# A change to a kernel

A Trainium2 kernel in raw Bass. Each change is traced through the code before it is run; then its result is given, and at the end why.

## The inputs

From the reference program:

~~~python
D_MODEL = 1024
BATCH = 1
SEQ = 256
DEPTH = 1
DEC_BATCH = 1
DEC_SEQ = 64
PAST_LEN = 128
CHUNK = 64
A_HEADS = 8
A_DK = 128
A_DV = 128
D_A = A_HEADS * A_DK
D_B = D_MODEL // 2
CONV_K = 31
N_EXPERTS = 16
N_GROUPS = 4
EXP_PER_GROUP = N_EXPERTS // N_GROUPS
TOP_K = 2
D_FF = D_MODEL
MASK_SCORE = -1.0e4
N_IN = 4 * D_A + 2 * D_B + 2 * D_MODEL
SPLITS = [D_A, 2 * D_A, 3 * D_A, 4 * D_A, 4 * D_A + D_B, 4 * D_A + 2 * D_B,
          4 * D_A + 2 * D_B + D_MODEL]
DN_ALPHA = (2 * DEPTH) ** 0.25
DN_BETA = (8 * DEPTH) ** -0.25
LN_EPS = 1e-5
kernel_name = "hgrn2_conformer_gated_moe_stream_step"
_drawn_inputs = setup_inputs
def setup_inputs(seed: int = 0) -> dict:
    key = jax.random.key(seed)
    ks = jax.random.split(key, 32)
    n = lambda i, s: jax.random.normal(ks[i], s, jnp.float32)
    return {
        "x_prompt": n(0, (BATCH, SEQ, D_MODEL)),
        "x_sample": n(1, (DEC_BATCH, DEC_SEQ, D_MODEL)),
        "state_hgrn": 0.3 * n(2, (DEPTH, DEC_BATCH, A_HEADS, A_DK, A_DV)),
        "state_conv": 0.5 * n(3, (DEPTH, DEC_BATCH, CONV_K - 1, D_B)),
        "ln_in_g": 1.0 + 0.05 * n(4, (D_MODEL,)),
        "ln_in_b": 0.05 * n(5, (D_MODEL,)),
        "w_in": n(6, (DEPTH, D_MODEL, N_IN)) * D_MODEL ** -0.5,
        "lb_logits": 0.5 * n(7, (DEPTH, D_A)),
        "hg_norm_g": 1.0 + 0.05 * n(8, (DEPTH, A_DV)),
        "w_o_a": n(9, (DEPTH, D_A, D_MODEL)) * (D_A ** -0.5 * DN_BETA),
        "conv_w": n(10, (DEPTH, CONV_K, D_B)) * CONV_K ** -0.5,
        "conv_b": 0.02 * n(11, (DEPTH, D_B)),
        "cn_g": 1.0 + 0.05 * n(12, (DEPTH, D_B)),
        "cn_b": 0.05 * n(13, (DEPTH, D_B)),
        "w_o_b": n(14, (DEPTH, D_B, D_MODEL)) * (D_B ** -0.5 * DN_BETA),
        "w_out": n(15, (DEPTH, D_MODEL, D_MODEL)) * (D_MODEL ** -0.5 * DN_BETA),
        "ln1_g": 1.0 + 0.05 * n(16, (DEPTH, D_MODEL)),
        "ln1_b": 0.05 * n(17, (DEPTH, D_MODEL)),
        "w_router": n(18, (D_MODEL, N_EXPERTS)) * D_MODEL ** -0.5,
        "router_bias": 0.01 * n(19, (N_EXPERTS,)),
        "w_gate_e": n(20, (DEPTH, N_EXPERTS, D_MODEL, D_FF)) * D_MODEL ** -0.5,
        "w_up_e": n(21, (DEPTH, N_EXPERTS, D_MODEL, D_FF)) * D_MODEL ** -0.5,
        "w_down_e": n(22, (DEPTH, N_EXPERTS, D_FF, D_MODEL)) * (D_FF ** -0.5 * DN_BETA),
        "ln2_g": 1.0 + 0.05 * n(23, (DEPTH, D_MODEL)),
        "ln2_b": 0.05 * n(24, (DEPTH, D_MODEL)),
    }
def setup_inputs(seed=0):
    import zlib
    import numpy as np
    out = dict(_drawn_inputs(seed))
    spreads = {}
    factors = {'state_hgrn': 6.875, 'hg_norm_g': 4.051, 'conv_b': 4.279, 'cn_g': 4.054, 'cn_b': 3.331}
    for name, (base, spread) in spreads.items():
        noise = np.random.default_rng([zlib.crc32(name.encode()), seed]).standard_normal(out[name].shape)
        drawn = base * np.exp(spread * noise) if base else spread * noise
        out[name] = __import__('jax').numpy.asarray(drawn.astype(out[name].dtype))
    for name, factor in factors.items():
        out[name] = (out[name] * factor).astype(out[name].dtype)
    return out
~~~

## The kernel

This version passes the check below. Parts that the changes do not touch are left out, as marked.

~~~python
from contextlib import ExitStack
import concourse.bass as bass
from concourse import mybir
F32 = mybir.dt.float32
F32R = mybir.dt.float32r
BF16 = mybir.dt.bfloat16
I32 = mybir.dt.int32
ALU = mybir.AluOpType
ACT = mybir.ActivationFunctionType
AX_X = mybir.AxisListType.X
P = 128
D = 1024
KT = D // P
SEQ, DEC = 256, 64
T = SEQ + DEC
HEADS = 8
DB = 512
CT = DB // P
TAPS = 31
HALO = TAPS - 1
UW = HALO + SEQ + HALO + DEC
CW = UW - HALO
NE = 16
# ... lines 24 to 34 left out
TILES = [(0, 128), (128, 128), (256, 64)]
LV = [64, 32, 16, 8, 4, 2, 1]
BLK = 64
LW = 7 * BLK
LEVEL_BANKS = [4, 5, 2]
NG = 12
# ... lines 41 to 46 left out
def shape_constants():
# ... lines 48 to 51 left out
    for t0, _ in TILES:
# ... lines 53 to 57 left out
    s, t = np.arange(P)[:, None] % BLK, np.arange(BLK)[None, :]
    m = [(s // (2 * h) == t // (2 * h)) & (s % (2 * h) < h) & (t % (2 * h) >= h) for h in LV[1:]]
# ... lines 60 to 67 stand in the diff
OB_BANKS = [3, 4, 0, 1]
class Chain:
    def __init__(self, eng, sem, per=0):
        self.eng, self.sem, self.per, self.base, self.n = eng, sem, per, 0, 0
    def turn(self, i):
        self.base, self.n = (i * self.per if self.per else 0), 0
    def __call__(self, ins):
        self.n += 1
        ins.then_inc(self.sem, 1)
        self.eng.wait_ge(self.sem, self.base + self.n)
    def end(self):
        assert self.n == self.per, (self.n, self.per)
def signal(eng, ins, sem, value):
    ins.then_inc(sem, 1)
    eng.wait_ge(sem, value)
def build(nc, a, o):
    with ExitStack() as ctx:
        def sb(name, shape, dt=F32):
            return ctx.enter_context(nc.sbuf_tensor(name, shape, dt))
        def sem(name):
            return ctx.enter_context(nc.semaphore(name))
# ... lines 89 to 95 stand in the diff
        y_out = ring[:, 0].rearrange("p b k n -> p (b k n)")[:, 0:3 * D].rearrange("p (t n) -> p t n", t=3)
        wslot = ring[:, :, :, :, :].rearrange("p g b k n -> p (g b k n)").rearrange("p (g n) -> p g n", g=SLOTS)
        slots = ring[:, RING - 1].rearrange("p b k n -> p b (k n)")
# ... lines 99 to 101 left out
        xT = sb("xT", [P, KT, T])
# ... lines 103 to 114 left out
        stats = sb("stats", [P, 3, 2, 6])
        mv = sb("mv", [P, 3, 2])
        rstd3 = sb("rstd3", [P, 3])
        shift0 = sb("shift0", [P, 1])
# ... lines 119 to 124 stand in the diff
            out, at = [], first
            for n in sizes:
                out.append(ar[:, at:at + n])
                at += n
            assert at <= AR, at
            return out
        ident = cst[:, 0:P]
# ... lines 132 to 136 left out
        x0f, _, maskf = carve(0, 3 * D, 2 * D + DB + P, LW)
        x0 = x0f.rearrange("p (t n) -> p t n", t=3)
        ucf, sgu_f, acc, alI = carve(9100, CT * UW, 2 * T, CW, P)
        uc = ucf.rearrange("p (b n) -> p b n", b=CT)
        sgu = sgu_f.rearrange("p (b n) -> p b n", b=2)
        (hq, hk, hV, he, hw, hls, hb, heb, hqeb, hkde, hkT, hAM, hAS, hSA, hosq, hrs, hebl, _, hSst, hSo) = carve(
            0, 2 * T, 2 * T, 384, T, T, T, T, T, T, T, 384, 3 * LW, 384, P, T, T, 4, 892, 2 * P, 2 * P)
# ... lines 144 to 147 left out
        mTf, sgbf, _, t12f, cnf, csq = carve(0, KT * T, KT * T, 2 * T, 2 * T, CT * T, CT * CW)
        gb1f, ncv = carve(7680, 2 * D, 2 * DB)
        crs = acc
        mT = mTf.rearrange("p (k n) -> p k n", k=KT)
        sgb = sgbf.rearrange("p (k n) -> p k n", k=KT)
        sgl = carve(2 * KT * T, KT * T)[0].rearrange("p (k n) -> p k n", k=KT)
        t12 = t12f.rearrange("p (b n) -> p b n", b=2)
# ... lines 155 to 160 stand in the diff
        x1T = xT
        b2, yaccf, wrt, rb, L16, S16, Z16, M16, N16, O1, O2, GT16, PS6, G3, G4, rt, cur, cnt, cnti, eXT0, ehs, eh, ehT, eos, ePm, eGm, eGT = carve(
            0, D, 3 * D, KT * NE, NE, *[48] * 8, 72, 24, 24, 144, 12, 20, 4, KT * P, D, D, KT * P, D, 384, 384, 384)
        yacc = yaccf.rearrange("p (t n) -> p t n", t=3)
        eXT = [v.rearrange("p (k n) -> p k n", k=KT) for v in (eXT0, xT[:, :, :].rearrange("p k n -> p (k n)")[:, 0:KT * P])]
        ehT = ehT.rearrange("p (k n) -> p k n", k=KT)
        ePm, eGm, eGT = (v.rearrange("p (t n) -> p t n", t=3) for v in (ePm, eGm, eGT))
        wrt = wrt.rearrange("p (k n) -> p k n", k=KT)
        L16, S16, Z16, M16, N16, O1, O2, GT16 = (v.rearrange("p (t n) -> p t n", t=3) for v in (L16, S16, Z16, M16, N16, O1, O2, GT16))
# ... lines 170 to 175 left out
        const_in, ident_in, mask_in, params_in = (sem(n) for n in ("const_in", "ident_in", "mask_in", "params_in"))
        wf_in, wq_in = sem("wf_in"), sem("wq_in")
        x_in = [sem(f"x_in{t}") for t in range(3)]
        setup_done, dve_step, act_step = sem("setup_done"), sem("dve_step"), sem("act_step")
        var0, rstd0, x0_mid, x0_ready, x0T_done = (sem(n) for n in ("var0", "rstd0", "x0_mid", "x0_ready", "x0T_done"))
        params_ready = sem("params_ready")
        wu_in = [sem(f"wu_in{c}") for c in range(CT)]
        u_done, sgu_ready, u_ready, conv_done, conv_step = (sem(n) for n in ("u_done", "sgu_ready", "u_ready", "conv_done", "conv_step"))
        xh_ready, xl_ready, whi_ready, wlo_ready, uhi_ready, ulo_ready, thi_ready, tlo_ready = (
            sem(n) for n in ("xh_ready", "xl_ready", "whi_ready", "wlo_ready", "uhi_ready", "ulo_ready", "thi_ready", "tlo_ready"))
        wg_in = [sem(f"wg_in{b}") for b in range(2)]
        wb_in = sem("wb_in")
        yb_done, mb_ready = sem("yb_done"), sem("mb_ready")
        wh_in = [sem(f"wh_in{b}") for b in range(2)]
        st_in = [sem(f"st_in{b}") for b in range(2)]
# ... lines 191 to 193 left out
        h = {n: sem(n) for n in names.split()}
        tailT_done, tail_stored = sem("tailT_done"), sem("tail_stored")
        cmean_done, cdiff_ready, csq_ready, cvar_done, crs_ready, cz_ready, cn_ready = (
            sem(n) for n in ("cmean_done", "cdiff_ready", "csq_ready", "cvar_done", "crs_ready", "cz_ready", "cn_ready"))
        wt_in = [sem(f"wt_in{j}") for j in range(4)]
        t_done, sgt_ready, og_ready, oa_done, m_ready = sem("t_done"), sem("sgt_ready"), sem("og_ready"), sem("oa_done"), sem("m_ready")
# ... lines 200 to 205 stand in the diff
        group_in = [sem(f"group_in{g}") for g in range(SLOTS)]
        names = ("group_used pick_ready gpick_ready eXT_done eXT_a eXT_b eGT_done eGT_sb silu_ready eh_ready ehT_done ehT_a ehT_b "
                 "eos_ready y_done y_added pick_step")
        e = {n: sem(n) for n in names.split()}
        var2, rstd2, y_ready, y_stored = (sem(n) for n in ("var2", "rstd2", "y_ready", "y_stored"))
        w_in_c, w_oa_c, w_out_k = a["w_in"], a["w_o_a"], a["w_out"]
# ... lines 212 to 214 left out
        def flat(v):
            return v.rearrange("p k n -> p (k n)")
        su = ring[:, 3].rearrange("p b k n -> p (b k n)").rearrange("p (c s k n) -> p c s k n", c=CT, s=2, k=KT)
        def parts(tensor, first, n):
            v = tensor[:, first:first + n]
            return v.bitcast(F32), v
        rf = ring[:, :, :, :, :].rearrange("p g b k n -> p (g b k n)")
        SLOT, PC = 8 * D, D
        xhF, xh = parts(split_x, 0, KT * T)
        _, xl = parts(split_x, KT * T, KT * T)
        whF, wh = parts(split_w, 0, 3 * PC)
        _, wl = parts(split_w, 3 * PC, 3 * PC)
# ... lines 227 to 229 left out
        u_hi = [[(piece(whF, q), piece(wh, q)) for q in range(2)], t_hi[0]]
        u_lo = [[(None, piece(wl, q)) for q in range(2)], t_lo[0]]
# ... lines 232 to 238 stand in the diff
        XT_D = {int(c[1]): j + 1 for j, c in enumerate(X_COPIES) if c[0] == "T"}
        XL = {int(c[1]): j + 1 for j, c in enumerate(X_COPIES) if c[0] == "L"}
# ... lines 241 to 246 left out
        def bcast(v, n):
            return v.rearrange("(o n) -> o n", o=1).to_broadcast([P, n])
        @block.sync
        def _(sp):
# ... lines 251 to 253 left out
            sp.dma_start(ident, a["consts"][:, 0:P]).then_inc(ident_in, 16)
            def cols(first, c):
                return column(w_in_c, first // P + c)
            def load_u(c):
                sp.dma_start(flat(su[:, c, 0]), cols(UA0, c)).then_inc(wu_in[c], 16)
                sp.dma_start(flat(su[:, c, 1]), cols(UB0, c)).then_inc(wu_in[c], 16)
            def load_head(i, b):
                c = 2 * i + b
                for s, first in ((0, F0), (1, Q0), (3, V0)):
                    sp.dma_start(flat(sh[:, b, s]), cols(first, c)).then_inc(wh_in[b], 16)
            def load_state(i, b):
                sp.dma_start(hSst[:, b, :], a["state_hgrn"][0, 0, bass.ds(2 * i + b, 1)].rearrange("o p n -> (o p) n")).then_inc(st_in[b], 16)
            def load_pair(b, tiles):
                for s, c in enumerate(tiles):
                    sp.dma_start(flat(stl[:, b, 8 * s:8 * s + 8]), column(w_in_c, c)).then_inc(wg_in[b], 16)
# ... lines 269 to 273 left out
            sp.dma_start(flat(sh[:, 0, 3]), cols(V0, 0)).then_inc(wh_in[0], 16)
# ... lines 275 to 300 left out
                load_pair(p - 2, (G0 // P + 2 * p, G0 // P + 2 * p + 1))
            with sp.Fori(2, NG // 2) as i:
# ... lines 303 to 309 stand in the diff
                load_oa(3 + 2 * b)
            for b in range(2):
# ... lines 312 to 314 left out
            sp.dma_start(gb1[:, 0, :], bcast(a["ln1_g"][0], D)).then_inc(gb1_in, 16)
            sp.dma_start(gb1[:, 1, :], bcast(a["ln1_b"][0], D)).then_inc(gb1_in, 16)
            sp.wait_ge(cn_ready, 8)
            sp.dma_start(g2, bcast(a["ln2_g"][0], D)).then_inc(gb2_in, 16)
            experts = [a[n] for n in ("w_gate_e", "w_up_e", "w_down_e")]
# ... lines 320 to 338 stand in the diff
                sp.wait_ge(e["group_used"], g - SLOTS + 1)
                load_group(0, g)
            with sp.Fori(1, PAIRS // 2 - 1) as i:
                for g in range(2 * PARTS):
                    sp.wait_ge(e["group_used"], 2 * PARTS * i + g - SLOTS + 1)
                    load_group(i, g)
            end_i = PAIRS // 2 - 1
            for g in range(2 * PARTS):
                sp.wait_ge(e["group_used"], 2 * PARTS * end_i + g - SLOTS + 1)
# ... lines 348 to 353 left out
            with sp.If(more != 0):
                sp.wait_ge(y_ready, 3)
                with sp.Fori(1, ROUNDS) as r:
                    with sp.Fori(0, PAIRS // 2) as i:
                        for g in range(2 * PARTS):
                            sp.wait_ge(e["group_used"], PARTS * PAIRS * r + 2 * PARTS * i + g - SLOTS + 1)
# ... lines 360 to 363 left out
            for t, (t0, c) in enumerate(TILES):
                sp.wait_ge(y_ready, t + 1)
                dst = o["y_prompt"][0, t0:t0 + c] if t < 2 else o["y_sample"][0]
                sp.dma_start(dst, y_out[0:c, t, :]).then_inc(y_stored, 16)
            sp.wait_ge(y_stored, 48)
        @block.tensor
# ... lines 370 to 386 stand in the diff
                pe.wait_ge(ready, value)
                for k in range(KT):
                    last = pe.transpose(ps[:, k, t0:t0 + n], x0[0:n, t, k * P:(k + 1) * P], ident[0:n, 0:n])
# ... lines 390 to 421 left out
            def value_tile(b, t):
                t0, n = TILES[t]
# ... lines 424 to 433 left out
            def levels(i, b, first):
# ... lines 435 to 440 left out
                for t, (t0, n) in enumerate(TILES):
                    bank = LEVEL_BANKS[t]
# ... lines 443 to 568 left out
            pe.wait_ge(sgt_ready, 2 * NG)
# ... lines 570 to 587 left out
            for d in range(KT):
                if d == 2 or d == 3:
                    pe.wait_ge(m_ready, d + 3)
                if d >= 4:
                    pe.wait_ge(mb_ready, d - 3)
# ... lines 593 to 625 stand in the diff
            mm(ps[:, 0, 0:3 * NE], tri, rt[:, 1].rearrange("p t n -> p (t n)"), True, False)
            mm(ps[:, 0, NE:3 * NE], ones, rt[:, 1, 0:1, :].to_broadcast([P, 2, NE]), False, False)
            mm(ps[:, 0, 2 * NE:3 * NE], ones, rt[:, 1, 1, :], False, True).then_inc(pos_done, 1)
# ... lines 629 to 632 left out
            def both(bank, lhs, g):
                for kk in range(2):
                    k = 2 * (g % 4) + kk
                    for hf in range(2):
                        for m in range(2):
                            last = mm(ps[64 * m:64 * m + 64, bank + hf, :], lhs[:, k, 64 * m:64 * m + 64], wring[:, g % SLOTS, m, kk, hf * 512:hf * 512 + 512],
                                      k == 0, k == KT - 1)
                return last
            def group(g, i):
                pe.wait_ge(group_in[g % SLOTS], 16 * (2 * PARTS // SLOTS) * i + 16 * (g // SLOTS) + 16)
            def gather(n, b, y_used):
                pe.wait_ge(e["pick_ready"], n + 1)
                if y_used is not None:
                    pe.wait_ge(e["y_added"], y_used)
                for k in range(KT):
                    for t in range(3):
                        last = mm(ps[:, 4 + k // 4, (k % 4) * P:(k % 4) * P + P], x1[:, t, k * P:k * P + P], ePm[:, t, :], t == 0, t == 2)
                    if k % 4 == 3:
                        last.then_inc(e["eXT_done"], 1)
# ... lines 652 to 660 stand in the diff
                for g in range(PARTS * b + 4, PARTS * b + 8):
                    group(g, i)
                    both(2, eXT[b], g).then_inc(e["group_used"], 1)
# ... lines 664 to 672 left out
            def down(n, i, b):
                pe.wait_ge(e["ehT_a"], n + 1)
                pe.wait_ge(e["ehT_b"], n + 1)
                for g in range(PARTS * b + 8, PARTS * b + 12):
                    group(g, i)
                    both(6, ehT, g).then_inc(e["group_used"], 1)
            def scatter(n, late=0):
                pe.wait_ge(e["eos_ready"], n + 1 + 3 * late)
                pe.wait_ge(e["eGT_sb"], n + 1)
                for t, (_, c) in enumerate(TILES):
                    for hf in range(2):
# ... lines 684 to 686 left out
                        mm(ps[0:c, 4 + j % 2, :], eGT[:, t, 0:c], eos[:, hf * 512:hf * 512 + 512], True, True).then_inc(e["y_done"], 1)
            def last_down(i, b, c):
# ... lines 689 to 696 left out
                last.then_inc(e["group_used"], 1)
            def last_scatter(c):
                pe.wait_ge(e["eos_ready"], PAIRS + c)
                if c >= 2:
                    pe.wait_ge(e["y_added"], 6 * (PAIRS - 1) + 3 * c - 3)
                for t, (_, n) in enumerate(TILES):
# ... lines 703 to 710 stand in the diff
                    gather(n + 1, 1 - b, None if begin else 6 * n)
                hidden_T(n)
                if end:
# ... lines 714 to 722 left out
                    last_down(i, b, 3)
                    last_scatter(2)
# ... lines 725 to 732 stand in the diff
                expert_pair(i, 0)
                expert_pair(i, 1)
# ... lines 735 to 751 left out
        def _(act):
            step = Chain(act, act_step)
# ... lines 754 to 769 stand in the diff
                n = 2 * i + b
                if first:
# ... lines 772 to 785 left out
            def t_high(i, b, q, first=False):
                n = 2 * i + b
                act.wait_ge(wg_in[b], i * 32 + 32)
                if not first:
                    act.wait_ge(t_done, 2 * n - 3 + q)
# ... lines 791 to 957 left out
            def out_gates(i, b, q):
                n = 2 * i + b
                act.wait_ge(t_done, 2 * n + q + 1)
                signal(act, act.activation(sgl[:, 2 * n + q, :], ps[:, GATE_BANKS[2 * b + q], 0:T], ACT.Silu), sgt_ready, 2 * n + q + 1)
            def gates(i, b, q):
                n = 2 * i + b
                act.wait_ge(t_done, 2 * n + q + 1)
# ... lines 965 to 975 left out
            for b in range(2):
# ... lines 977 to 985 stand in the diff
            act.preload_act_table_set("silu_and_others")
            act.wait_ge(cz_ready, 1)
# ... lines 988 to 1012 stand in the diff
            def hidden_copy(n):
                act.wait_ge(e["ehT_done"], n + 1)
                signal(act, act.activation(ehT[:, 0:4, :], ps[:, 0, :].rearrange("p (k n) -> p k n", k=4), ACT.Copy), e["ehT_a"], n + 1)
                act.wait_ge(e["eGT_done"], n + 1)
                signal(act, act.activation(eGT[:, :, :].rearrange("p t n -> p (t n)")[:, 0:T], ps[:, 2, 0:T], ACT.Copy), e["eGT_sb"], n + 1)
            def down_copy(n, late=0):
                act.wait_ge(e["group_used"], PARTS * n + 12)
                signal(act, act.activation(eos, ps[:, 6:8, :].rearrange("p b n -> p (b n)"), ACT.Copy), e["eos_ready"], n + 1 + 3 * late)
            def last_copy(c):
                act.wait_ge(e["group_used"], PARTS * (PAIRS - 1) + 9 + c)
# ... lines 1023 to 1034 left out
            def late_pair(i, b):
                n = 2 * i + b
                gather_copy(n, b)
# ... lines 1038 to 1044 stand in the diff
            expert_pair(PAIRS // 2 - 1, 0)
            expert_pair(PAIRS // 2 - 1, 1, end=True)
# ... lines 1047 to 1060 left out
        def _(pool):
# ... lines 1062 to 1115 left out
        def _(dve):
# ... lines 1117 to 1122 left out
            def norm_stats(halves, t, n, ch):
                for hf in range(2):
                    ch(dve.bn_stats(stats[0:n, t, hf, :], halves[hf]))
            def norm_gain(dst, src, t, n, g, ch):
                ch(dve.scalar_tensor_tensor(dst, src, mv[0:n, t, 0:1], g, ALU.subtract, ALU.mult))
            def norm_offset(dst, t, n, b, rstd, ready, before=0):
                dve.wait_ge(rstd, before + t + 1)
                signal(dve, dve.scalar_tensor_tensor(dst, dst, rstd3[0:n, t:t + 1], b, ALU.mult, ALU.add), ready, before + t + 1)
# ... lines 1131 to 1368 left out
                    step(ins)
            signal(dve, ins, cz_ready, 1)
# ... lines 1371 to 1399 stand in the diff
                return v.rearrange("p (t o) -> p t o", o=1).to_broadcast(w3)
# ... lines 1401 to 1408 left out
            dve.wait_ge(router_in, 32)
# ... lines 1410 to 1455 left out
            def picks(n, p):
                pk.turn(n)
                pk(dve.tensor_copy(cur, rt[:, 0:3:2, :, bass.ds(2 * p, 2)]))
                signal(dve, dve.tensor_tensor(pm4, slots_wide, slot_of(cur[:, 0]), ALU.is_equal), e["pick_ready"], n + 1)
                pk.end()
            def gate_picks(n, used=None):
                if used is not None:
# ... lines 1463 to 1470 stand in the diff
                signal(dve, dve.tensor_tensor(eh, ehs, ps[:, 2:4, :].rearrange("p b n -> p (b n)"), ALU.mult), e["eh_ready"], n + 1)
# ... lines 1472 to 1500 left out
            dve.wait_ge(yacc_ready, 3)
# ... lines 1502 to 1508 stand in the diff
                expert_pair(i, 0)
# ... lines 1510 to 1542 left out
            with dve.If(more != 0):
                with dve.Fori(1, ROUNDS) as r:
                    dve.tensor_scalar(rt[:, 0], rt[:, 0], float(-CAP), None, ALU.add).then_inc(h["round"], 1)
# ... lines 1546 to 1555 left out
_INS = ["x_prompt", "x_sample", "state_hgrn", "state_conv", "ln_in_g", "ln_in_b", "w_in", "lb_logits", "hg_norm_g", "w_o_a",
# ... lines 1557 to 1560 left out
def kernel(**inputs):
# ... lines 1562 to 1566 left out
    given = {n: _np.ascontiguousarray(inputs[n]) for n in _INS}
    given["consts"], given["masks"] = shape_constants()
# ... lines 1569 to 1575 stand in the diff
    small = {n: given.pop(n) for n in _SMALL}
    rows = _np.concatenate([small["conv_w"][0], small["conv_b"], small["cn_g"], small["cn_b"], small["state_conv"][0, 0]], 0)
    given["params"] = _np.ascontiguousarray(_np.concatenate([
# ... lines 1579 to 1588 left out
~~~

## The check

Each version is built for the chip and then run in the instruction-level simulator with its race detector on. The run must end, and the outputs must be finite and agree with the reference within bounds. A version can fail by a data race, a semaphore race, a deadlock, NaN or inf, wrong values, a read of memory that it has not written, or a refusal by the build. The simulator fills memory that was never written with NaN and refuses most reads of bytes that still belong to an earlier tile.

## Change 1, to the kernel above

~~~diff
--- before.py
+++ after.py
@@ -60,8 +60,9 @@
     m.append(s == t)
     return c, np.stack(m, 1).reshape(P, LW).astype(np.float32)
 X_COPIES = ("T1", "T3", "L0", "L1", "T6", "L2", "L3", "L4", "L5", "L6", "L7")
-X1_BANKS = [6, 7, 0, 1, 2, 3]
-LOGIT_BANKS = [6, 7, 0]
+ORDER = [2, 0, 1]
+X1_BANKS = [6, 7, 4, 5, 0, 1]
+LOGIT_BANKS = [6, 7, 4]
 U_BANKS = [(0, 1), (2, 3), (5, 7), (1, 3)]
 GATE_BANKS = [4, 6, 7, 3]
 OA_BANKS = [0, 1, 2, 5]
@@ -89,7 +90,7 @@
         with ExitStack() as early:
             x_at, w_at = 8 * D, 16 * D
             split_t, split_x, _, split_w = (early.enter_context(nc.sbuf_tensor(name, [P, n], F32R)) for name, n in (
-                ("split_t", x_at), ("split_x", 2 * KT * T), ("split_gap", w_at - x_at - 2 * KT * T), ("split_w", 6 * D)))
+                ("split_t", x_at), ("split_x", 2 * KT * T), ("split_gap", w_at - x_at - 2 * KT * T), ("split_w", 8 * D)))
         ring = sb("ring", [P, RING, 2, 4, D])
         wring = ring[:, :, :, :, :].rearrange("p g b k n -> p (g b k n)").rearrange("p (g m k n) -> p g m k n", g=SLOTS, m=2, k=2)
         QN = D // 4
@@ -119,6 +120,8 @@
         one1 = sb("one1", [P, 1])
         eps1 = sb("eps1", [P, 1])
         AR = 11950
+        with ExitStack() as early:
+            mix_lo = early.enter_context(nc.sbuf_tensor("mix_lo", [P, KT * T], F32R))
         ar = sb("ar", [P, AR])
         ps = ctx.enter_context(nc.psum_tensor("ps", [P, 8, 512], F32))
         def carve(first, *sizes):
@@ -155,6 +158,7 @@
         cn = cnf.rearrange("p (c n) -> p c n", c=CT)
         csq = csq.rearrange("p (c n) -> p c n", c=CT)
         ncv = ncv.rearrange("p (s n) -> p s n", s=2)
+        moved = carve(10760, 512)[0]
         gb1 = gb1f.rearrange("p (g n) -> p g n", g=2)
         x1 = mid[:, 0:3 * D].rearrange("p (t n) -> p t n", t=3)
         g2 = mid[:, 3 * D:4 * D]
@@ -200,6 +204,8 @@
         wo_in = sem("wo_in")
         gb1_in, gb2_in, router_in = (sem(n) for n in ("gb1_in", "gb2_in", "router_in"))
         mix_done, var1, rstd1, x1_ready, x1T_done, x1T_sb = (sem(n) for n in ("mix_done", "var1", "rstd1", "x1_ready", "x1T_done", "x1T_sb"))
+        wo_high, wo_low, mix_high, mix_low_ready, mix_halves, half_moved = (
+            sem(n) for n in ("wo_high", "wo_low", "mix_high", "mix_low_ready", "mix_halves", "half_moved"))
         yacc_ready = sem("yacc_ready")
         logit_done, lmax_ready, lexp_ready, chosen, pos_done, routed = (
             sem(n) for n in ("logit_done", "lmax_ready", "lexp_ready", "chosen", "pos_done", "routed"))
@@ -232,7 +238,13 @@
         xhk, xhkF, xlk = (v.rearrange("p (k n) -> p k n", k=KT) for v in (xh, xhF, xl))
         sh = slots[:, :, :].rearrange("p b (s k n) -> p b s k n", s=4, k=KT)
         stl = slots[:, :, 0:24 * P].rearrange("p b (k n) -> p b k n", n=P)
-        so = ring[:, 2].rearrange("p b k n -> p (b k) n")
+        so = ring[:, 2].rearrange("p b k n -> p (b k n)")
+        soH = split_t[:, 0:8 * D].bitcast(F32)
+        so_hi, so_lo = (v[:, 0:8 * D].rearrange("p (h k n) -> p h k n", h=2, k=KT) for v in (split_t, split_w))
+        mhF, mh = (v.rearrange("p (k n) -> p k n", k=KT) for v in parts(split_x, 0, KT * T))
+        so_k = so.rearrange("p (h k n) -> p h k n", h=2, k=KT)
+        soH_k = soH.rearrange("p (h k n) -> p h k n", h=2, k=KT)
+        ml = mix_lo[:, :].rearrange("p (k n) -> p k n", k=KT)
         sob = [rf[:, at:at + D] for at in (*[SLOT + 2 * KT * T + k * D for k in range(3)], 3 * SLOT + 3 * D)]
         xp = a["x_prompt"][0].rearrange("(t p) n -> t p n", p=P)
         xs = a["x_sample"][0]
@@ -303,7 +315,7 @@
                 for b in range(2):
                     sp.wait_ge(tlo_ready, 4 * i + 2 * b - 2)
                     load_pair(b, (2 * i + b - 4 + GA0 // P, 2 * i + b - 4 + GB0 // P))
-            sp.dma_start(flat(so), w_out_k).then_inc(wo_in, 16)
+            sp.dma_start(so, w_out_k).then_inc(wo_in, 16)
             for b in range(2):
                 sp.wait_ge(tlo_ready, 2 * NG - 2 + 2 * b)
                 load_oa(2 + 2 * b)
@@ -320,19 +332,18 @@
             def load_group(i, g):
                 src = experts[g % PARTS // 4]
                 sp.dma_start(wslot[:, g % SLOTS, :], column(src, 4 * (2 * i + g // PARTS) + g % 4)).then_inc(group_in[g % SLOTS], 16)
-            sp.wait_ge(t_done, 2 * NG)
-            load_group(0, 0)
-            load_group(0, 1)
-            sp.wait_ge(yb_done, 8)
-            load_group(0, 2)
+            sp.wait_ge(mb_ready, 8)
+            sp.dma_start(wrt, a["w_router"].rearrange("(k p) n -> p k n", p=P)).then_inc(router_in, 16)
+            sp.dma_start(rb, bcast(a["router_bias"], NE)).then_inc(router_in, 16)
             load_group(0, 3)
             load_group(0, 6)
             load_group(0, 7)
-            sp.wait_ge(mb_ready, 8)
-            sp.dma_start(wrt, a["w_router"].rearrange("(k p) n -> p k n", p=P)).then_inc(router_in, 16)
-            sp.dma_start(rb, bcast(a["router_bias"], NE)).then_inc(router_in, 16)
             sp.wait_ge(mix_done, 3)
+            load_group(0, 0)
             load_group(0, 4)
+            sp.wait_ge(mix_done, 4)
+            load_group(0, 1)
+            load_group(0, 2)
             load_group(0, 5)
             sp.dma_start(b2, bcast(a["ln2_b"][0], D)).then_inc(gb2_in, 16)
             for g in range(SLOTS, 2 * PARTS):
@@ -370,17 +381,6 @@
         def _(pe):
             def mm(out, lhsT, rhs, start, stop):
                 return pe.matmul(out, lhsT, rhs, start=start, stop=stop)
-            def to_features(src, ready, done, copied, banks, first=0, end=3):
-                for t in range(first, end):
-                    n = TILES[t][1]
-                    pe.wait_ge(ready, t + 1)
-                    for hf in range(2):
-                        bank = banks[2 * t + hf]
-                        if bank in banks[:2 * t + hf]:
-                            pe.wait_ge(copied, banks.index(bank) + 1)
-                        for k in range(4):
-                            last = pe.transpose(ps[:, bank, k * P:k * P + n], src[0:n, t, (4 * hf + k) * P:(4 * hf + k + 1) * P], ident[0:n, 0:n])
-                        last.then_inc(done, 1)
             pe.wait_ge(ident_in, 16)
             for t, (ready, value) in enumerate(((x0_mid, 2), (x0_ready, 1), (x0_ready, 2))):
                 t0, n = TILES[t]
@@ -593,33 +593,73 @@
                 for k in range(CT):
                     last = mm(ps[:, OB_BANKS[d % 4], 0:T], sob[k][:, d * P:d * P + P], cn[:, k, :], k == 0, k == CT - 1)
                 last.then_inc(yb_done, 1)
-            pe.wait_ge(mb_ready, 8)
-            pe.wait_ge(m_ready, 8)
-            pe.wait_ge(wo_in, 16)
-            for t, (t0, n) in enumerate(TILES):
+            def x1_features(pos, hf):
+                t0, n = TILES[ORDER[pos]]
+                pe.wait_ge(x1_ready, pos + 1 + (hf if pos == 2 else 0))
+                for k in range(4):
+                    last = pe.transpose(ps[:, X1_BANKS[2 * pos + hf], k * P:k * P + n], x1[0:n, ORDER[pos], (4 * hf + k) * P:(4 * hf + k + 1) * P], ident[0:n, 0:n])
+                last.then_inc(x1T_done, 1)
+            def logits(pos):
+                t0, n = TILES[ORDER[pos]]
                 for k in range(KT):
-                    for hf in range(2):
-                        last = mm(ps[0:n, 2 * t + hf, :], mT[:, k, t0:t0 + n], so[:, k, hf * 512:hf * 512 + 512], k == 0, k == KT - 1)
-                    if k == 0:
-                        for kk in range(KT):
-                            mm(ps[0:n, 2 * t + kk // 4, (kk % 4) * P:(kk % 4) * P + P], xT[:, kk, t0:t0 + n], alI, False, False)
-                last.then_inc(mix_done, 1)
-                if t == 1:
-                    to_features(x1, x1_ready, x1T_done, x1T_sb, X1_BANKS, 0, 1)
+                    if k % 4 == 0:
+                        pe.wait_ge(x1T_sb, 2 * pos + 1 + k // 4)
+                    last = mm(ps[0:n, LOGIT_BANKS[pos], 0:NE], x1T[:, k, t0:t0 + n], wrt[:, k, :], k == 0, k == KT - 1)
+                last.then_inc(logit_done, 1)
             def keep_busy(count):
                 for _ in range(count):
                     mm(ps[:, 2, :], ident, x1[:, 0, 0:512], True, True)
-            def logits(t):
+            def mix_step(out, t, hf, k):
                 t0, n = TILES[t]
-                pe.wait_ge(x1T_sb, 2 * t + 2)
+                mm(out, mh[:, k, t0:t0 + n], so_hi[:, hf, k, :], k == 0, False)
+                mm(out, mh[:, k, t0:t0 + n], so_lo[:, hf, k, :], False, False)
+                return mm(out, ml[:, k, t0:t0 + n], so_hi[:, hf, k, :], False, k == KT - 1)
+            def residual(out, t, hf):
+                t0, n = TILES[t]
+                for kk in range(4):
+                    mm(out[:, kk * P:kk * P + P], xT[:, 4 * hf + kk, t0:t0 + n], alI, False, False)
+            pe.wait_ge(wo_in, 16)
+            pe.wait_ge(m_ready, 8)
+            sides = [ps[64 * hf:64 * hf + 64, 4, :] for hf in range(2)]
+            for k in range(KT):
+                pe.wait_ge(mb_ready, k + 1)
+                for hf in range(2):
+                    mm(sides[hf], mT[:, k, SEQ:T], so_k[:, hf, k, :], k == 0, k == KT - 1).then_inc(mix_halves, 1)
+                if k == 0:
+                    for kk in range(4):
+                        for hf in range(2):
+                            mm(sides[hf][:, kk * P:kk * P + P], xT[:, 4 * hf + kk, SEQ:T], alI, False, False)
+            for k in range(KT):
+                pe.wait_ge(mix_high, k + 1)
+                pe.wait_ge(mix_low_ready, k + 1)
+                pe.wait_ge(wo_low, k + 1)
+                for hf in range(2):
+                    last = mix_step(ps[:, hf, :], 0, hf, k)
+                    if k == 0:
+                        residual(ps[:, hf, :], 0, hf)
+                if k == 1:
+                    pe.wait_ge(half_moved, 1)
+                    mm(ps[0:64, 5, :], ident[64:128, 64:128], moved[64:128, :], True, True).then_inc(mix_done, 1)
+            last.then_inc(mix_done, 1)
+            for hf in range(2):
                 for k in range(KT):
-                    last = mm(ps[0:n, LOGIT_BANKS[t], 0:NE], x1T[:, k, t0:t0 + n], wrt[:, k, :], k == 0, k == KT - 1)
-                last.then_inc(logit_done, 1)
-            pe.wait_ge(router_in, 32)
-            to_features(x1, x1_ready, x1T_done, x1T_sb, X1_BANKS, 1, 2)
-            logits(0)
+                    last = mix_step(ps[:, 2 + hf, :], 1, hf, k)
+                    if k == 0:
+                        residual(ps[:, 2 + hf, :], 1, hf)
+                    if hf == 1 and k == 3:
+                        x1_features(1, 0)
+                        x1_features(1, 1)
+                    if hf == 1 and k == 6:
+                        pe.wait_ge(router_in, 32)
+                        logits(0)
+                if hf == 0:
+                    last.then_inc(mix_done, 1)
+                    x1_features(0, 0)
+                    x1_features(0, 1)
+            last.then_inc(mix_done, 1)
             logits(1)
-            to_features(x1, x1_ready, x1T_done, x1T_sb, X1_BANKS, 2, 3)
+            x1_features(2, 0)
+            x1_features(2, 1)
             logits(2)
             keep_busy(6)
             pe.wait_ge(chosen, 1)
@@ -652,9 +692,9 @@
             def gate(n, i, b):
                 for g in range(PARTS * b, PARTS * b + 4):
                     if g % PARTS == 0:
-                        pe.wait_ge(e["eXT_a"], n + 1)
+                        pe.wait_ge(e["eXT_a"], n + 2)
                     if g % PARTS == 2:
-                        pe.wait_ge(e["eXT_b"], n + 1)
+                        pe.wait_ge(e["eXT_b"], n + 2)
                     group(g, i)
                     both(0, eXT[b], g).then_inc(e["group_used"], 1)
             def up(i, b):
@@ -703,8 +743,8 @@
                     mm(ps[0:n, 3 * (c % 2) + t, 0:QN], eGT[:, t, 0:n], eos[:, c * QN:c * QN + QN], True, True).then_inc(e["y_done"], 1)
             def expert_pair(i, b, begin=False, end=False):
                 n = 2 * i + b
-                gate(n, i, b)
                 if not begin:
+                    gate(n, i, b)
                     scatter(n - 1)
                 up(i, b)
                 if not end:
@@ -725,8 +765,29 @@
                     last_scatter(3)
                 else:
                     down(n, i, b)
-            gather(0, 0, None)
+            def first_gather(k):
+                for t in range(3):
+                    last = mm(ps[:, 4 + k // 2, (k % 2) * P:(k % 2) * P + P], x1[:, t, k * P:k * P + P], ePm[:, t, :], t == 0, t == 2)
+                if k % 2:
+                    last.then_inc(e["eXT_done"], 1)
+            def first_gate(g):
+                group(g, 0)
+                both(0, eXT[0], g).then_inc(e["group_used"], 1)
+            pe.wait_ge(e["pick_ready"], 1)
+            for k in range(5):
+                first_gather(k)
             pe.wait_ge(routed, 1)
+            pe.wait_ge(e["eXT_a"], 1)
+            first_gate(0)
+            first_gather(5)
+            pe.wait_ge(e["eXT_b"], 1)
+            first_gate(1)
+            first_gather(6)
+            first_gather(7)
+            pe.wait_ge(e["eXT_a"], 2)
+            first_gate(2)
+            pe.wait_ge(e["eXT_b"], 2)
+            first_gate(3)
             expert_pair(0, 0, begin=True)
             expert_pair(0, 1)
             with pe.Fori(1, PAIRS // 2 - 1) as i:
@@ -754,16 +815,18 @@
             act.dma_start(params[:, :], a["params"]).then_inc(params_in, 16)
             act.preload_act_table_set("natural_log_exp_and_others")
             act.wait_ge(setup_done, 1)
-            def rstd_of(var, ready, ch, t, before=0):
-                act.wait_ge(var, before + t + 1)
+            def rstd_of(var, ready, ch, t, before=0, pos=None):
+                value = before + (t if pos is None else pos) + 1
+                act.wait_ge(var, value)
                 ch(act.activation(rstd3[:, t:t + 1], mv[:, t, 1:2], ACT.Ln, bias=eps1[:, :]))
-                signal(act, act.activation(rstd3[:, t:t + 1], rstd3[:, t:t + 1], ACT.Exp, scale=-0.5), ready, before + t + 1)
-            def copy_features(dst, done, copied, banks, t):
-                t0, n = TILES[t]
-                for hf in range(2):
-                    act.wait_ge(done, 2 * t + hf + 1)
-                    src = ps[:, banks[2 * t + hf], :].rearrange("p (k n) -> p k n", k=4)[:, :, 0:n]
-                    signal(act, act.activation(dst[:, 4 * hf:4 * hf + 4, t0:t0 + n], src, ACT.Copy), copied, 2 * t + hf + 1)
+                signal(act, act.activation(rstd3[:, t:t + 1], rstd3[:, t:t + 1], ACT.Exp, scale=-0.5), ready, value)
+            def copy_features(pos, hf):
+                t0, n = TILES[ORDER[pos]]
+                act.wait_ge(x1T_done, 2 * pos + hf + 1)
+                src = ps[:, X1_BANKS[2 * pos + hf], :].rearrange("p (k n) -> p k n", k=4)[:, :, 0:n]
+                signal(act, act.activation(x1T[:, 4 * hf:4 * hf + 4, t0:t0 + n], src, ACT.Copy), x1T_sb, 2 * pos + hf + 1)
+            def out_high(j):
+                signal(act, act.activation(split_t[:, j * D:(j + 1) * D], so[:, j * D:(j + 1) * D], ACT.Copy), wo_high, j + 1)
             cc = Chain(act, h["hc_act"], 6)
             pc = Chain(act, h["hp_act"], 1)
             def w_high(i, b, q, first=False):
@@ -977,9 +1040,14 @@
                 for q in range(2):
                     gates(NG // 2 - 1, b, q)
             act.preload_act_table_set("natural_log_exp_and_others")
+            act.wait_ge(wo_in, 16)
+            for j in range(4):
+                out_high(j)
             act.wait_ge(cdiff_ready, 1)
             act.wait_ge(h["so_stored"], 256)
             signal(act, act.activation(csq, cT, ACT.Square), csq_ready, 1)
+            out_high(4)
+            out_high(5)
             act.wait_ge(cvar_done, 1)
             step(act.activation(crs, ps[:, 7, 0:CW], ACT.Ln, bias=eps1[:, :], scale=1.0 / DB))
             signal(act, act.activation(crs, crs, ACT.Exp, scale=-0.5), crs_ready, 1)
@@ -988,25 +1056,34 @@
             for c in range(CT):
                 for s, (dst, src) in enumerate(((slice(0, SEQ), slice(0, SEQ)), (slice(SEQ, T), slice(SEQ + HALO, CW)))):
                     signal(act, act.activation(cn[:, c, dst], cT[:, c, src], ACT.Silu, scale=vt[:, c, 32:33], bias=vt[:, c, 33:34]), cn_ready, 2 * c + s + 1)
+            out_high(6)
+            out_high(7)
             act.wait_ge(tailT_done, 1)
             for s in range(2):
                 step(act.activation(ncv[0:HALO, s, :], ps[0:HALO, 6 + s, :], ACT.Copy))
                 act.dma_start(o[("new_conv_prompt", "new_conv_sample")[s]][0, 0], ncv[0:HALO, s, :]).then_inc(tail_stored, 16)
             act.preload_act_table_set("natural_log_exp_and_others")
-            rstd_of(var1, rstd1, step, 0)
-            rstd_of(var1, rstd1, step, 1)
-            copy_features(x1T, x1T_done, x1T_sb, X1_BANKS, 0)
-            copy_features(x1T, x1T_done, x1T_sb, X1_BANKS, 1)
-            rstd_of(var1, rstd1, step, 2)
-            copy_features(x1T, x1T_done, x1T_sb, X1_BANKS, 2)
+            for d in range(KT):
+                act.wait_ge(mb_ready, d + 1)
+                signal(act, act.activation(mh[:, d, 0:SEQ], mT[:, d, 0:SEQ], ACT.Copy), mix_high, d + 1)
+            act.wait_ge(mix_halves, 2 * KT)
+            signal(act, act.activation(moved[64:128, :], ps[64:128, 4, :], ACT.Copy), half_moved, 1)
+            rstd_of(var1, rstd1, step, ORDER[0], pos=0)
+            rstd_of(var1, rstd1, step, ORDER[1], pos=1)
+            for pos in range(2):
+                copy_features(pos, 0)
+                copy_features(pos, 1)
+            rstd_of(var1, rstd1, step, ORDER[2], pos=2)
+            copy_features(2, 0)
+            copy_features(2, 1)
             act.wait_ge(lmax_ready, 1)
             signal(act, act.activation(L16, L16, ACT.Exp), lexp_ready, 1)
-            act.wait_ge(x1_ready, 3)
+            act.wait_ge(x1_ready, 4)
             for t, (_, n) in enumerate(TILES):
                 signal(act, act.activation(yacc[0:n, t, :], x1[0:n, t, :], ACT.Copy, scale=ALPHA), yacc_ready, t + 1)
             def gather_copy(n, b):
-                act.wait_ge(e["eXT_done"], 2 * n + 1)
-                signal(act, act.activation(eXT[b][:, 0:4, :], ps[:, 4, :].rearrange("p (k n) -> p k n", k=4), ACT.Copy), e["eXT_a"], n + 1)
+                act.wait_ge(e["eXT_done"], 2 * n + 3)
+                signal(act, act.activation(eXT[b][:, 0:4, :], ps[:, 4, :].rearrange("p (k n) -> p k n", k=4), ACT.Copy), e["eXT_a"], n + 2)
             def gate_silu(n):
                 act.wait_ge(e["group_used"], PARTS * n + 4)
                 signal(act, act.activation(ehs, ps[:, 0:2, :].rearrange("p b n -> p (b n)"), ACT.Silu), e["silu_ready"], n + 1)
@@ -1038,7 +1115,11 @@
                 gate_silu(n)
                 hidden_copy(n)
                 down_copy(n, 1)
-            gather_copy(0, 0)
+            def first_copy(q, value):
+                act.wait_ge(e["eXT_done"], q + 1)
+                signal(act, act.activation(eXT[0][:, 2 * q:2 * q + 2, :], ps[:, 4 + q, 0:2 * P].rearrange("p (k n) -> p k n", k=2), ACT.Copy), e["eXT_a"], value)
+            first_copy(0, 1)
+            first_copy(2, 2)
             with act.Fori(0, PAIRS // 2 - 1) as i:
                 expert_pair(i, 0)
                 expert_pair(i, 1)
@@ -1371,29 +1452,64 @@
             for n in range(4, 8):
                 recurrent(n)
             step(dve.tensor_scalar(alI, ident, ALPHA, None, ALU.mult))
+            def mix_low(d):
+                dve.wait_ge(mix_high, d + 1)
+                signal(dve, dve.tensor_tensor(ml[:, d, 0:SEQ], mT[:, d, 0:SEQ], mhF[:, d, 0:SEQ], ALU.subtract), mix_low_ready, d + 1)
             for d in range(KT):
                 dve.wait_ge(yb_done, d + 1)
                 step(dve.tensor_tensor(t12[:, d % 2, :], ps[:, OB_BANKS[d % 4], 0:T], sgb[:, d, :], ALU.mult))
                 signal(dve, dve.tensor_tensor(mT[:, d, :], mT[:, d, :], t12[:, d % 2, :], ALU.add), mb_ready, d + 1)
-            def stats1(t, n):
-                dve.wait_ge(mix_done, t + 1)
-                norm_stats([ps[0:n, 2 * t, :], ps[0:n, 2 * t + 1, :]], t, n, step)
-                signal(dve, dve.bn_aggr(mv[0:n, t, :], stats[0:n, t, :, :].rearrange("p s n -> p (s n)")), var1, t + 1)
-            def apply1(t, n):
-                norm_gain(x1[0:n, t, :], ps[0:n, 2 * t:2 * t + 2, :].rearrange("p b n -> p (b n)"), t, n, gb1[0:n, 0, :], step)
-                norm_offset(x1[0:n, t, :], t, n, gb1[0:n, 1, :], rstd1, x1_ready)
+                if d:
+                    mix_low(d - 1)
+            mix_low(KT - 1)
+            def out_low(k):
+                dve.wait_ge(mix_halves, 2 * k + 2)
+                signal(dve, dve.tensor_tensor(so_lo[:, :, k, :], so_k[:, :, k, :], soH_k[:, :, k, :], ALU.subtract), wo_low, k + 1)
+            dve.wait_ge(wo_high, 8)
+            for k in range(KT):
+                out_low(k)
+            def mix_banks(pos):
+                return ((4, 5), (0, 1), (2, 3))[pos]
+            def stats1(pos, hf):
+                t = ORDER[pos]
+                n = TILES[t][1]
+                step(dve.bn_stats(stats[0:n, t, hf, :], ps[0:n, mix_banks(pos)[hf], :]))
+            def mean1(pos):
+                t = ORDER[pos]
+                n = TILES[t][1]
+                signal(dve, dve.bn_aggr(mv[0:n, t, :], stats[0:n, t, :, :].rearrange("p s n -> p (s n)")), var1, pos + 1)
+            def apply1(pos):
+                t = ORDER[pos]
+                n, first = TILES[t][1], mix_banks(pos)[0]
+                norm_gain(x1[0:n, t, :], ps[0:n, first:first + 2, :].rearrange("p b n -> p (b n)"), t, n, gb1[0:n, 0, :], step)
+                dve.wait_ge(rstd1, pos + 1)
+                signal(dve, dve.scalar_tensor_tensor(x1[0:n, t, :], x1[0:n, t, :], rstd3[0:n, t:t + 1], gb1[0:n, 1, :], ALU.mult, ALU.add), x1_ready, pos + 1)
+            def apply_half(pos, hf):
+                t = ORDER[pos]
+                n, cut = TILES[t][1], slice(hf * 512, hf * 512 + 512)
+                norm_gain(x1[0:n, t, cut], ps[0:n, mix_banks(pos)[hf], :], t, n, gb1[0:n, 0, cut], step)
+                dve.wait_ge(rstd1, pos + 1)
+                signal(dve, dve.scalar_tensor_tensor(x1[0:n, t, cut], x1[0:n, t, cut], rstd3[0:n, t:t + 1], gb1[0:n, 1, cut], ALU.mult, ALU.add), x1_ready, pos + 1 + hf)
             step(dve.memset(x1[DEC:P, 2, :], 0.0))
             dve.wait_ge(gb1_in, 32)
-            stats1(0, 128)
-            apply1(0, 128)
-            stats1(1, 128)
-            apply1(1, 128)
-            stats1(2, 64)
-            apply1(2, 64)
+            for pos in range(2):
+                dve.wait_ge(mix_done, pos + 1)
+                stats1(pos, 0)
+                stats1(pos, 1)
+                mean1(pos)
+                apply1(pos)
+            dve.wait_ge(mix_done, 3)
+            stats1(2, 0)
+            dve.wait_ge(mix_done, 4)
+            stats1(2, 1)
+            mean1(2)
+            apply_half(2, 0)
+            apply_half(2, 1)
             step(dve.memset(L16, 0.0))
-            for t, (_, n) in enumerate(TILES):
-                dve.wait_ge(logit_done, t + 1)
-                step(dve.tensor_copy(L16[0:n, t, :], ps[0:n, LOGIT_BANKS[t], 0:NE]))
+            for pos, t in enumerate(ORDER):
+                n = TILES[t][1]
+                dve.wait_ge(logit_done, pos + 1)
+                step(dve.tensor_copy(L16[0:n, t, :], ps[0:n, LOGIT_BANKS[pos], 0:NE]))
             mx = cnt[:, 0:3]
             w3 = [P, 3, NE]
             def b3(v):
@@ -1463,8 +1579,8 @@
                     dve.wait_ge(e["eGT_done"], used)
                 signal(dve, dve.tensor_tensor(gm4, pm4, slot_of(cur[:, 1]), ALU.mult), e["gpick_ready"], n + 1)
             def gather_copy(n, b):
-                dve.wait_ge(e["eXT_done"], 2 * n + 2)
-                signal(dve, dve.tensor_copy(eXT[b][:, 4:8, :], ps[:, 5, :].rearrange("p (k n) -> p k n", k=4)), e["eXT_b"], n + 1)
+                dve.wait_ge(e["eXT_done"], 2 * n + 4)
+                signal(dve, dve.tensor_copy(eXT[b][:, 4:8, :], ps[:, 5, :].rearrange("p (k n) -> p k n", k=4)), e["eXT_b"], n + 2)
             def hidden(n):
                 dve.wait_ge(e["group_used"], PARTS * n + 8)
                 dve.wait_ge(e["silu_ready"], n + 1)
@@ -1502,7 +1618,11 @@
             dve.wait_ge(tail_stored, 32)
             picks(0, 0)
             count()
-            gather_copy(0, 0)
+            def first_copy(q, value):
+                dve.wait_ge(e["eXT_done"], q + 1)
+                signal(dve, dve.tensor_copy(eXT[0][:, 2 * q:2 * q + 2, :], ps[:, 4 + q, 0:2 * P].rearrange("p (k n) -> p k n", k=2)), e["eXT_b"], value)
+            first_copy(1, 1)
+            first_copy(3, 2)
             expert_pair(0, 0, begin=True)
             expert_pair(0, 1)
             with dve.Fori(1, PAIRS // 2 - 1) as i:
@@ -1569,7 +1689,7 @@
     for n in ("w_in", "w_o_a"):
         w = given[n][0]
         given[n] = _np.ascontiguousarray(w.reshape(KT, P, -1, P).transpose(2, 1, 0, 3)).reshape(-1, P, KT * P)
-    given["w_out"] = _np.ascontiguousarray(given["w_out"][0].reshape(KT, P, D).transpose(1, 0, 2)).reshape(P, KT * D)
+    given["w_out"] = _np.ascontiguousarray(given["w_out"][0].reshape(KT, P, 2, D // 2).transpose(1, 2, 0, 3)).reshape(P, KT * D)
     given["w_down_end"] = _np.ascontiguousarray(given["w_down_e"][0, NE - 2:].reshape(2, KT, P, 4, D // 4).transpose(3, 2, 0, 1, 4)).reshape(4, P, 4 * D)
     for n in ("w_gate_e", "w_up_e", "w_down_e"):
         given[n] = _np.ascontiguousarray(given[n][0].reshape(PAIRS, 2, 4, 2, P, D).transpose(0, 2, 4, 1, 3, 5)).reshape(4 * PAIRS, P, 4 * D)
~~~

### Trace

**Step 1. The hunks in order.**
- Constants: `ORDER = [2, 0, 1]`; `X1_BANKS` becomes 6, 7, 4, 5, 0, 1 and `LOGIT_BANKS` 6, 7, 4. `OB_BANKS = [3, 4, 0, 1]` is untouched.
- Buffers: `split_w` grows to 8*D. `mix_lo` is opened and closed just before `ar`. `moved` is `ar` 10760 to 11272.
- Semaphores: `wo_high`, `wo_low`, `mix_high`, `mix_low_ready`, `mix_halves`, `half_moved`.
- Views: `so_hi` on `split_t`, `so_lo` on `split_w`, `mh` on `split_x`, `ml` on `mix_lo`.
- Sync: router loads and expert groups are reordered behind `mb_ready`, `mix_done` 3 and 4.
- Tensor: `to_features` is removed. The output projection is rewritten, tile 2 first, in bank 4, then tile 0 in banks 0, 1 and tile 1 in banks 2, 3. The first gather and gate are interleaved.
- Scalar: `out_high`, `mix_high` copies, the `moved` copy, new `copy_features`, `first_copy`.
- Vector: `mix_low`, `out_low`, position-ordered `stats1`, `apply1`, `apply_half`, `first_copy`.
- Host: `w_out` is laid out by half.

**Step 2. Do the aliased weight views hold the right bytes?** One ring row is 8*D words. `split_t` covers 0 to 8D, `split_x` starts at 8D, `split_w` covers 16D to 24D. `so = ring[:, 2]` is also 16D to 24D, so `so_lo` is `so` itself and `out_low` works in place. Its wait is `mix_halves, 2 * k + 2`, so both fp32 reads of `so_k[:, hf, k, :]` have completed. `so_hi` lies over old `split_t` pieces; the last `gates` call waits for `t_done` 24, and `out_high` follows it on the same queue. The views agree.

**Step 3. Is `ml` safe over `mT`?** `mix_lo` (2560 words) is released before `ar` is allocated, so it coincides with `mTf` at `ar` 0 to 2560, under the same idiom as the ring. `mix_low(d)` writes columns 0 to 255 after `mix_high` d + 1, which follows the scalar copy's read. Tile 2 reads only `SEQ:T`. `dve.wait_ge(mix_high, d + 1)` closes it.

**Step 4. Do early expert loads hit live operands?** Slots are 4D words: slot 0 is `so_hi[:, 0]`, slot 4 is `so_lo[:, 0]`. `mix_done` reaches 1 at the `moved` matmul, 2 after tile 0, 3 after tile 1's first half, 4 at the end. At 3, no later matmul reads half 0; slots 1, 2, 5 wait for 4. Slot 3 is 12D to 16D, clear of `mh` (8D to 10.5D); `sob` pieces there are done when `mb_ready` is 8. Matmuls complete in program order, so these counts suffice.

**Step 5. Which waits left with the removed block?** The old projection began with `pe.wait_ge(mb_ready, 8)`. The new one begins:
`pe.wait_ge(wo_in, 16)`, `pe.wait_ge(m_ready, 8)`, then per k `pe.wait_ge(mb_ready, k + 1)`.
At k = 0 the requirement is only `mb_ready` 1, and the first matmuls write `sides[hf]`, both halves of bank 4, with start set.

**Step 6. Who else holds bank 4 then?** The preceding loop writes `ps[:, OB_BANKS[d % 4], 0:T]`. With 3, 4, 0, 1, bank 4 carries d = 1 and d = 5. Its printed waits are `m_ready` d + 3 for d = 2, 3 and `if d >= 4: pe.wait_ge(mb_ready, d - 3)`. Hence d = 5 waits for `mb_ready` 2, and d = 7 for `mb_ready` 4. After the loop the tensor queue knows only that the vector engine has finished d = 0 to 3.

The vector engine reads d = 5 with `ps[:, OB_BANKS[d % 4], 0:T]` after `yb_done` 6, and announces that read's end with `mb_ready` 6.

By hand: after d = 7 issues, `mb_ready` >= 4 is known. The k = 0 wait for 1 is already met. `sides[0]` and `sides[1]` then overwrite all 128 partitions of bank 4. Nothing requires `mb_ready` 6 until k = 5. The d = 5 product may be unread or in the middle of being read.

**Step 7. Could another wait order it?** `wo_in` is a DMA of `w_out` into the ring; its issue precedes the last printed `load_oa` calls on the sync queue and depends on no `mb_ready` value. `m_ready` concerns the `oa` results that the mb sum adds to. Vector lines that raise it are left out, but the mb loop reads `mT[:, d, :]` already made, and the loop needs `m_ready` only up to 6 at d = 3; a value of 8 does not mean that d = 5 of the later sum was read. `yb_done` is raised by the tensor engine itself. No printed wait closes the pair.

The Trainium skill's PSUM page says that a tensor write and a vector read in one bank and quadrant collide, that hardware does not arbitrate, and that semaphores must guard by bank and quadrant. Here even the bytes overlap, columns 0 to 319.

**Step 8. Do banks 0 and 1 have the same fault?** d = 6 and 7 use them. Tile 0 waits for `wo_low` 1, raised by the vector engine after its whole mb loop, which waits on each `mb_ready`. That one is ordered. Bank 3 is last read at d = 4, before `wo_low` too.

**Step 9. Remaining banks.** `x1_features(1, ...)` writes 4, 5 after `x1_ready` 2, following `apply1(0)`. Position 2 writes 0, 1 after `x1_ready` 3; the vector engine left those at `x1_ready` 2. `logits` in 6, 7, 4 follow the matching `x1T_sb` copies. `moved` shares 12 words with `crs`, read before `cz_ready`, which the scalar engine has awaited.

**Step 10. Waits for ever?** `half_moved` needs `mix_halves` 16, issued before tile 0. `wo_low` needs `wo_high` 8, whose last copies follow `cn_ready`; none needs the mix. No cycle appears. First gather: `eXT_done` reaches 4, `eXT_a` and `eXT_b` reach 2; for n = 1 the copies wait for 5 and 6 and signal 3, which `gate` awaits as n + 2. The counts meet.

**Step 11. Operand legality.** `mix_step` pairs F32R with F32R and both were written as F32R. The `moved` matmul takes both operands from partitions 64 to 127 and writes partitions 0 to 63 of bank 5, a whole row tile and column tile. Nothing printed is refused.

**Step 12. Weighing.** The forecast is a data race on PSUM bank 4: the first tile 2 matmuls against the vector engine's read of d = 5, with `mb_ready` 6 not awaited. The missing order holds on every schedule; wrong values could follow from the same overwrite but rank behind the race report.

Verdict before the run: it fails with a data race (chance of passing: 4 in 100).

### Result

The version failed with a data race.

~~~text
PsumBankConflict: PSUM bank conflict (core 0): DVE READ(ps) and the earlier PE WRITE(ps) both use PSUM bank 4, partitions 0-31, and nothing orders them: the earlier instruction is PE instruction #1873 and engine DVE is only synchronized with PE instructions through #1864.
Prior Instruction I-1906 :  PE Matmult wait:S[mb_ready]>=1 out=[dt.float32@ps_set+2048:[[4096, 64], [1, 512]]] in=[dt.float32@ring_set+16384:[[32768, 128], [1, 512]], dt.float32@ar_set+256:[[11950, 128], [1, 64]]] start_tensor_calc=True stop_tensor_calc=False tile_size=(128, 64) tile_position=(0, 0)  update:S[mix_halves]++1
Current Instruction I-6291 : DVE TensorTensor wait:S[yb_done]>=6 out=[dt.float32@ar_set+6080:[[11950, 128], [1, 320]]] in=[dt.float32@ps_set+2048:[[4096, 128], [1, 320]], dt.float32@ar_set+4160:[[11950, 128], [1, 320]]] op=AluOpType.mult  update:S[dve_step]++1
~~~

## Trying a fix

Step 6 found it. `mb_ready>=1` in the message is the k = 0 wait; `ps_set+2048` is `sides[0]` in bank 4; the DVE multiply under `yb_done>=6` is d = 5. The tensor queue needs `mb_ready` 6 before that first write; later k may keep k + 1.

~~~diff
--- before.py
+++ after.py
@@ -623,5 +623,5 @@
             sides = [ps[64 * hf:64 * hf + 64, 4, :] for hf in range(2)]
             for k in range(KT):
-                pe.wait_ge(mb_ready, k + 1)
+                pe.wait_ge(mb_ready, max(k + 1, 6))
                 for hf in range(2):
                     mm(sides[hf], mT[:, k, SEQ:T], so_k[:, hf, k, :], k == 0, k == KT - 1).then_inc(mix_halves, 1)
~~~

The sixth `mb_ready` increment follows the vector engine's d = 5 multiply, so both halves of bank 4 are free when tile 2 starts; k = 6 and 7 still wait for 7 and 8. All eight `yb_done` increments come earlier on the tensor queue, so no cycle arises, and no count or space changes. The remaining risk is a second fault behind the first, in the many reordered buffers or in left-out lines. Chance of passing: 77 in 100.

The patched version passed the check.

The pass confirms the sixth `mb_ready` as enough for bank 4, and the check reports no second fault; the patched version was not run on a chip. The patch cures the fault. It gives up the overlap of k = 0 to 3 with the sums of d = 4 and 5, and of k = 4 with the sum of d = 5. Swapping 3 and 4 in `OB_BANKS`, with a wait for 5, is another place to mend, untested.

## Why change 1 failed

A tensor write to a PSUM bank must wait for the bank's last reader, as the Trainium skill's PSUM page asks by bank and quadrant. Before the change `pe.wait_ge(mb_ready, 8)` did that for every bank of the `mb` loop. On a chip a collision is not arbitrated, raises an error and mostly gives the reader wrong data; an overwrite landing before the read loses the product.

The trace in hindsight. Steps 5 to 7 decided it: the removed wait, the bank's second use at d = 5, and the count proved only to 4. The run bears out step 8 as well: the order for banks 0, 1 and 3 is untouched in the patched version. Step 7 on `m_ready` and step 9 on the reads of `crs` rest partly on left-out lines.

To carry over. When one wait for a whole loop's result is split into per-iteration waits, check what each iteration writes, PSUM by bank and quadrant, against every earlier access that the old full count used to cover, not only against the operands of that iteration.
